# A change to a kernel

A Trainium2 kernel in raw Bass. Each change is traced through the code before it is run; then its result is given, and at the end why.

## The inputs

From the reference program:

~~~python
D_MODEL = 1024
BATCH = 1
SEQ = 256
DEPTH = 2
DEC_BATCH = 8
DEC_SEQ = 8
PAST_LEN = 2048
PAGE_SIZE = 128
GM_WIDTH = 1024
GM_GROUPS = 4
GM_GROUP_DIM = GM_WIDTH // GM_GROUPS
GM_CHUNK = 128
HG_HEADS = 8
HG_DK = 128
HG_DV = 128
HG_WIDTH = HG_HEADS * HG_DK
HG_CHUNK = 64
D_FF = 2816
N_EXPERTS = 8
TOP_K = 2
D_FF_EXPERT = 2816
N_DENSE = (DEPTH + 1) // 2
N_MOE = DEPTH // 2
IN_COLS = 2 * GM_WIDTH + 4 * HG_WIDTH + 2 * D_MODEL
EPS = 1e-6
kernel_name = "hybrid_gmlp_hgrn2_decoder_step"
_drawn_inputs = setup_inputs
def setup_inputs(seed: int = 0) -> dict:
    key = jax.random.key(seed)
    ks = jax.random.split(key, 40)
    nrm = lambda k, shape, s: jax.random.normal(k, shape, jnp.float32) * s
    d = D_MODEL
    return {
        "x_prompt": nrm(ks[0], (BATCH, SEQ, d), 1.0),
        "x_sample": nrm(ks[1], (DEC_BATCH, DEC_SEQ, d), 1.0),
        "c_prompt": nrm(ks[2], (BATCH, d), 1.0),
        "c_sample": nrm(ks[3], (DEC_BATCH, d), 1.0),
        "state_hgrn": nrm(ks[4], (DEPTH, DEC_BATCH, HG_HEADS, HG_DK, HG_DV), 0.5),
        "w_in": nrm(ks[5], (DEPTH, d, IN_COLS), d ** -0.5),
        "gm_ln_w": 1.0 + nrm(ks[6], (DEPTH, GM_WIDTH), 0.02),
        "gm_ln_b": nrm(ks[7], (DEPTH, GM_WIDTH), 0.02),
        "gm_ws": nrm(ks[8], (DEPTH, GM_GROUPS, GM_CHUNK, GM_CHUNK), GM_CHUNK ** -0.5),
        "gm_bs": 1.0 + nrm(ks[9], (DEPTH, GM_GROUPS, GM_CHUNK), 0.02),
        "hg_lb_raw": nrm(ks[10], (DEPTH, HG_WIDTH), 0.5),
        "hg_norm_w": 1.0 + nrm(ks[11], (DEPTH, HG_DV), 0.02),
        "w_branch_a": nrm(ks[12], (DEPTH, GM_WIDTH, d), GM_WIDTH ** -0.5),
        "w_branch_b": nrm(ks[13], (DEPTH, HG_WIDTH, d), HG_WIDTH ** -0.5),
        "w_out": nrm(ks[14], (DEPTH, d, d), d ** -0.5),
        "w_ada": nrm(ks[15], (DEPTH, d, 6 * d), 0.5 * d ** -0.5),
        "b_ada": nrm(ks[16], (DEPTH, 6 * d), 0.02),
        "norm_pre_mix": 1.0 + nrm(ks[17], (DEPTH, d), 0.02),
        "norm_post_mix": 1.0 + nrm(ks[18], (DEPTH, d), 0.02),
        "norm_pre_ffn": 1.0 + nrm(ks[19], (DEPTH, d), 0.02),
        "norm_post_ffn": 1.0 + nrm(ks[20], (DEPTH, d), 0.02),
        "w_ffn_gate": nrm(ks[21], (N_DENSE, d, D_FF), d ** -0.5),
        "w_ffn_up": nrm(ks[22], (N_DENSE, d, D_FF), d ** -0.5),
        "w_ffn_down": nrm(ks[23], (N_DENSE, D_FF, d), D_FF ** -0.5),
        "w_router": nrm(ks[24], (N_MOE, d, N_EXPERTS), d ** -0.5),
        "b_router": nrm(ks[25], (N_MOE, N_EXPERTS), 0.01),
        "w_exp_gate": nrm(ks[26], (N_MOE, N_EXPERTS, d, D_FF_EXPERT), d ** -0.5),
        "w_exp_up": nrm(ks[27], (N_MOE, N_EXPERTS, d, D_FF_EXPERT), d ** -0.5),
        "w_exp_down": nrm(ks[28], (N_MOE, N_EXPERTS, D_FF_EXPERT, d), D_FF_EXPERT ** -0.5),
    }
def setup_inputs(seed=0):
    import zlib
    import numpy as np
    out = dict(_drawn_inputs(seed))
    spreads = {}
    factors = {'gm_ln_w': 7.736,
     'gm_ln_b': 8.885,
     'gm_bs': 10.394,
     'hg_norm_w': 3.793,
     'norm_post_mix': 2.731,
     'norm_post_ffn': 3.095,
     'b_router': 2.852}
    for name, (base, spread) in spreads.items():
        noise = np.random.default_rng([zlib.crc32(name.encode()), seed]).standard_normal(out[name].shape)
        drawn = base * np.exp(spread * noise) if base else spread * noise
        out[name] = __import__('jax').numpy.asarray(drawn.astype(out[name].dtype))
    for name, factor in factors.items():
        out[name] = (out[name] * factor).astype(out[name].dtype)
    return out
~~~

## The kernel

This version passes the check below. Parts that the changes do not touch are left out, as marked.

~~~python
from contextlib import ExitStack
import numpy as np
import concourse.bass as bass
from concourse import mybir
F32 = mybir.dt.float32
F32R = mybir.dt.float32r
I32 = mybir.dt.int32
U8 = mybir.dt.uint8
U32 = mybir.dt.uint32
ALU = mybir.AluOpType
ACT = mybir.ActivationFunctionType
AX = mybir.AxisListType
P = 128
D = 1024
# ... lines 15 to 17 left out
TS = NS * LS
T = TP + TS
SEQS = 1 + NS
TT = 3
# ... lines 22 to 24 left out
KF = FF // P
NE = 8
DEPTH = 2
EPS = 1e-6
CW = 256
LEVELS = [1, 2, 4, 8, 16, 32, 64]
ADA_TILES = 6 * KD
EXTRA = 4
JOBS = NE + EXTRA
GROUPS = [(0, 512), (1024, 512), (2048, 384)]
GPAIRS = KD * len(GROUPS)
PAIRS = GPAIRS + KF // 2
HI_RING, RAW_RING = 5, 7
AHEAD = 2
def side_units():
    units = {p: [] for p in range(PAIRS)}
    for d in range(KD):
# ... lines 42 to 48 stand in the diff
        number += len(units[p])
# ... lines 50 to 61 stand in the diff
TURNED = {tile_at(k)[0]: s for units in SIDE.values() for s, what, k in units if what == "turn"}
PARTS = ["f", "q", "v", "i", "u", "g", "A", "ga", "gb", "B", "O"]
COL = {"u": 0, "v": 1024, "q": 2048, "f": 3072, "i": 4096, "g": 5120, "ga": 6144, "gb": 7168}
RIDES = {("ga", 0): [(0, "o", 0), (9, "norm", 0)],
         ("ga", 1): [(0, "o", 1), (4, "within", 0), (9, "norm", 1)],
         ("ga", 2): [(0, "o", 2), (4, "read", 0), (9, "norm", 2), (10, "step", 0), (12, "step", 1)],
         ("ga", 3): [(0, "o", 3), (4, "read", 1), (9, "norm", 3), (10, "step", 2), (12, "step", 3)],
         ("gb", 0): [(0, "read", 2), (4, "step", 4), (6, "step", 5), (8, "read", 3), (12, "step", 6), (14, "step", 7)],
         ("gb", 1): [(0, "read", 4), (4, "step", 8), (6, "step", 9), (8, "read", 5), (12, "step", 10), (14, "step", 11)],
         ("gb", 2): [(0, "read", 6), (4, "read", 7), (8, "spread", 0), (9, "spread", 1), (10, "step", 12), (12, "step", 13),
# ... lines 72 to 84 left out
ADA_GROUPS = [(0, SC1), (0, SH1), (0, G1), (0, SH2), (0, SC2), (0, G2),
# ... lines 86 to 92 left out
def weight_units():
    units, places, ends, rows_at, turn_at = [], {}, {}, {}, {}
# ... lines 95 to 123 left out
C_ID, C_IOTA, C_TRI, C_UPPER, C_SEQ, C_IOTA8, C_N = 0, 128, 256, 384, 512, 520, 528
# ... lines 125 to 144 left out
class Seen:
    def __init__(self, eng):
        self.eng, self.n = eng, {}
    def next(self, sem):
        self.n[id(sem)] = self.n.get(id(sem), 0) + 1
        self.eng.wait_ge(sem, self.n[id(sem)])
# ... lines 151 to 154 left out
    def step(self, ins, sem):
        ins.then_inc(sem, 1)
        self.next(sem)
def build(nc, a, out):
    ctx = ExitStack()
    with ctx:
        sems = {}
        def sem(name):
            if name not in sems:
                sems[name] = ctx.enter_context(nc.semaphore(name))
            return sems[name]
        low = (nc.sbuf_base + 31) // 32 * 32
        def at(name, shape, dt, offset):
            return nc.alloc_sbuf_tensor_at(name, shape, dt, offset=low + offset, align_bytes=16)
        RING = 0
        O_X = 73728
        O_H1 = O_X + 10240
# ... lines 172 to 176 left out
        O_I = O_K + 10240
# ... lines 178 to 183 left out
        SC = at("sc", [P, 2560], F32, RING + 57344)
# ... lines 185 to 191 left out
        X = at("x", [P, KD, T], F32, O_X)
# ... lines 193 to 217 left out
        PAUSE_O = [[O_I, O_I + 4096, O_I + 8192, O_V, O_F, O_F + 4096, O_F + 8192, O_V + 4096],
                   [O_H1, O_H1 + 4096, O_H1 + HLB, O_H1 + HLB + 4096, O_H2, O_H2 + 4096, O_H2 + HLB, O_H2 + HLB + 4096]]
# ... lines 220 to 224 left out
        PRH = at("prh", [P, KF, T], F32R, O_F)
        PRL = at("prl", [P, KF, T], F32R, O_F + 4 * KF * T)
# ... lines 227 to 234 stand in the diff
        GTH = at("gth", [P, KF, P], F32R, O_I)
        GTL = at("gtl", [P, KF, P], F32R, O_I + 11264)
        PM = at("pm", [P, TT, P], F32R, O_I + 22528)
# ... lines 238 to 244 stand in the diff
        YEH = at("yeh", [P, D], F32R, O_R + 10752)
        PTS = at("pts", [P, T], F32R, O_R + 14848)
        SPARE = at("spare", [P, 1], F32, O_R + 2304)
        R0 = O_R + 320
        LG = at("lg", [P, TT, NE], F32, R0)
        TOPV = at("topv", [P, TT, 8], F32, R0 + 96)
        TOPI = at("topi", [P, TT, 8], U32, R0 + 192)
# ... lines 252 to 260 left out
        WJ = at("wj", [P, TT, JOBS + 1], F32, R0 + 1376)
        OH = at("oh", [P, 3, NE], F32, R0 + 1568)
        JT = at("jt", [P, TT, NE], F32, R0 + 1696)
        XI = at("xi", [1, 8], I32, R0 + 1824)
        XF = at("xf", [P, 8], F32, R0 + 1856)
        o = O_M
        CF = at("cf", [P, C_N], F32, o)
# ... lines 268 to 288 left out
        T1 = at("t1", [P, 2, 2, T], F32, o + 13536)
        BGS = at("bgs", [P, T], F32, O_A + 7680)
# ... lines 291 to 296 stand in the diff
        for l in range(DEPTH):
            for p in PARTS:
                src = {"A": a["w_branch_a"], "B": a["w_branch_b"], "O": a["w_out"]}.get(p, a["w_in"])
                wide[l, p] = (src[l].rearrange("(k p) n -> p k n", p=P), COL.get(p, 0))
# ... lines 301 to 308 left out
        ada_made, rows_out, turned = sem("ada_made"), sem("rows_out"), sem("turned")
        aux_in, aux_out = sem("aux_in"), sem("aux_out")
# ... lines 311 to 314 left out
        m_raw = [sem(f"m_raw{n}") for n in range(RAW_RING)]
        m_hi, m_lo, m_used = sem("m_hi"), sem("m_lo"), sem("m_used")
# ... lines 317 to 322 stand in the diff
        def hm_unit(t, k, number):
            n = P if k < 4 else TS
            return t[0:n, k // 2, 512 * (k % 2):512 * (k % 2) + 512], PS[0:n, 4 + number % 2, :]
# ... lines 326 to 333 left out
        mark = {}
        block = ctx.enter_context(nc.Block())
        @block.sync
        def _(sp):
# ... lines 338 to 341 left out
            def load_unit(n):
                kind, what = UNITS[n]
                if kind == "ada":
                    g, k = what
                    l, part = ADA_GROUPS[g]
                    src = ada_src[l][:, k:k + 1, part * D:(part + 1) * D]
                else:
                    c, part = what
                    if GU_BASE <= c < DOWN_BASE:
                        i, j = (c - GU_BASE) // 2, (c - GU_BASE) % 2
                        src = (gate_src, up_src)[j][:, 4 * part:4 * part + 4, i * CW:(i + 1) * CW]
                    elif DOWN_BASE <= c < DOWN_BASE + 4:
                        k = c - DOWN_BASE
                        src = down_src[:, 4 * part:min(4 * part + 4, KF), k * CW:(k + 1) * CW]
                    else:
# ... lines 357 to 359 left out
                        src = w[:, 4 * part:4 * part + 4, c0 + k * CW:c0 + (k + 1) * CW]
                if n >= RAW_UNITS:
                    sp.wait_ge(unit_used, n - RAW_UNITS + 1)
                sp.dma_start(RAW[:, n % RAW_UNITS, 0:unit_columns(n)].rearrange("p (k n) -> p k n", k=src.shape[1]),
                             src).then_inc(raw_in[n % RAW_UNITS], 16)
            last = (ENDS[BASE[0, "gb"] + 3], ENDS[DOWN_BASE - 1], ENDS[BASE[1, "gb"] + 3])
            for n in range(len(UNITS)):
                load_unit(n)
                for s in range(3):
                    first = last[s] + RAW_UNITS - 1
                    if n == first and s != 1:
                        sp.wait_ge(sem("on_made"), s // 2 + 1)
# ... lines 372 to 374 left out
            def load_job(job, e, first=False):
# ... lines 376 to 378 left out
                for n in range(PAIRS):
                    if not (first and n < RAW_RING):
                        sp.wait_ge(m_used, job * PAIRS + (n - RAW_RING + 1))
                    for j in range(2):
                        if n < GPAIRS:
                            (c0, w), k = GROUPS[n // KD], n % KD
                            src = (g, u)[j][:, k:k + 1, c0:c0 + 2 * w]
                        else:
                            w, kf = 512, 2 * (n - GPAIRS) + j
                            src = d[:, kf:kf + 1, :]
                        sp.dma_start(MRAW[:, n % RAW_RING, 2 * w * j:2 * w * (j + 1)].unsqueeze(1),
                                     src).then_inc(m_raw[n % RAW_RING], 16)
            sp.wait_ge(unit_used, len(UNITS))
            sp.wait_ge(psum_out, CHUNKS)
            load_job(0, 0, first=True)
            with sp.Fori(1, NE) as job:
                load_job(job, job)
            sp.wait_ge(sem("routed"), 1)
            extra = sp.value_load(XI[0:1, 4:5], min_val=0, max_val=EXTRA)
            with sp.Fori(0, EXTRA) as k:
                with sp.If(k < extra):
                    e = sp.value_load(XI[0:1, bass.ds(k, 1)], min_val=0, max_val=NE - 1)
                    load_job(k + NE, e)
            for n in range(HI_RING):
# ... lines 403 to 408 stand in the diff
            V = nc.vector
            made_lo = [0]
            def lo_until(n):
                while made_lo[0] < min(n, len(SPLIT)):
# ... lines 413 to 415 left out
                    V.tensor_tensor(WLO[:, u % RAW_UNITS, 0:w], RAW[:, u % RAW_UNITS, 0:w],
                                    WHI[:, h % HI_UNITS, 0:w].bitcast(F32), ALU.subtract).then_inc(lo_made, 1)
                    made_lo[0] += 1
            def modulation(g, bank=7):
# ... lines 420 to 428 left out
                ins.then_inc(ada_made, 1)
# ... lines 430 to 438 left out
            def aux():
                see.next(aux_in)
                x[0] += 1
                return 4 + (x[0] - 1) % 2
            def st(ins):
                see.step(ins, dve_step)
# ... lines 445 to 447 left out
            def stats_dve(n, size, tiles, rows=P):
# ... lines 449 to 453 left out
                see.step(V.reciprocal(RSTD[0:rows, 0:n], RST[0:rows, 0:n]), dve_step if rows == P else sem("heads_rstd"))
# ... lines 455 to 460 left out
            def pre_norm_dve(l, w, shift, scale, parts, with_stats=True, lows=None):
# ... lines 462 to 464 left out
                dve.wait_ge(ada_made, max(made_group(l, shift), made_group(l, scale)))
# ... lines 466 to 596 left out
            for l in range(DEPTH):
# ... lines 598 to 612 left out
                def scores(level, units):
                    for k in range(units):
                        b = aux()
                        if k < 4:
                            src = PS[:, b, :].rearrange("p (h t) -> p h t", h=4)
                            dst = SC[:, k * 512:(k + 1) * 512].rearrange("p (h t) -> p h t", h=4)
                            m = CM[:, level:level + 1, :].broadcast_to([P, 4, P])
                        else:
                            src = PS[0:TS, b, :].rearrange("p (h t) -> p h t", h=8)
                            dst = SC[0:TS, 2048:2560].rearrange("p (h t) -> p h t", h=8)
# ... lines 623 to 625 left out
                def level_scores(n):
                    m = LEVELS[n]
                    for k in range(2):
                        b = aux()
                        src = PS[:, b, :].rearrange("p (h t b i) -> p t h b i", h=4, t=2, i=m)
                        for t in range(2):
                            u = 2 * t + k
                            dst = SC[:, u * 512:(u + 1) * 512].rearrange("p (h b two i) -> p h b two i", h=4, two=2, i=m)
# ... lines 634 to 638 left out
                    if m < LS:
                        b = aux()
                        src = PS[0:TS, b, :].rearrange("p (h b two i) -> p h b two i", h=8, two=2, i=m)
                        dst = SC[0:TS, 2048:2560].rearrange("p (h b two i) -> p h b two i", h=8, two=2, i=m)
# ... lines 643 to 855 left out
                for d in range(0, KD, 2):
                    see.next(sem("h_hi"))
                    V.tensor_tensor(v3(H1L)[:, d:d + 2, :], HT[:, d:d + 2, :], v3(H1H)[:, d:d + 2, :].bitcast(F32),
                                    ALU.subtract).then_inc(sem("o_lo"), 1)
                after(c)
                for k in range(4):
# ... lines 862 to 871 left out
                    see.next(sem("merged_hi"))
# ... lines 873 to 911 left out
            def m_lo_part(job, n):
                w = 4 * GROUPS[n % PAIRS // KD][1] if n % PAIRS < GPAIRS else 2 * D
                dve.wait_ge(m_hi, job * PAIRS + (n + 1))
                V.tensor_tensor(MLO[:, n % RAW_RING, 0:w], MRAW[:, n % RAW_RING, 0:w],
                                MHI[:, n % HI_RING, 0:w].bitcast(F32), ALU.subtract).then_inc(m_lo, 1)
            def choose(job):
# ... lines 918 to 933 stand in the diff
            dve.wait_ge(sem("wr_in"), 32)
            see.next(sem("lg_in"))
            V.tensor_tensor(LG[:, 0:2, :], PS[:, 0, 0:16].rearrange("p (t e) -> p t e", e=8),
                            BR[:, :].unsqueeze(1).broadcast_to([P, 2, NE]), ALU.add)
# ... lines 938 to 945 left out
            V.tensor_tensor(PR[:, :, 0:1], TOPV[:, :, 1:2], TOPV[:, :, 0:1], ALU.subtract).then_inc(sem("top_made"), 1)
            io = CF[:, C_IOTA8:C_IOTA8 + 8].unsqueeze(1).broadcast_to([P, TT, NE])
            V.tensor_tensor(S1[:, :, :], io, TOPF[:, :, 0:1].broadcast_to([P, TT, NE]), ALU.is_equal)
# ... lines 949 to 956 stand in the diff
            st(V.tensor_tensor(PR[:, :, 3:4], PR[:, :, 0:1], PR[:, :, 2:3], ALU.mult))
            V.tensor_tensor(S1[:, :, :], S1[:, :, :], PR[:, :, 2:3].broadcast_to([P, TT, NE]), ALU.mult)
            st(V.tensor_tensor(S2[:, :, :], S2[:, :, :], PR[:, :, 3:4].broadcast_to([P, TT, NE]), ALU.mult))
            st(V.tensor_tensor(WT[:, :, :], S1[:, :, :], S2[:, :, :], ALU.add))
            see.next(sem("pos_in"))
# ... lines 962 to 966 left out
            V.tensor_copy(POSJ[:, :, 0:NE], POS[:, :, :])
            V.tensor_copy(WJ[:, :, 0:NE], WT[:, :, :])
# ... lines 969 to 979 stand in the diff
                elif part <= EXTRA:
                    extra_table(part - 1)
                else:
                    st(V.tensor_copy(XF[:, 4:5], CNT[:, 5, NE - 1:NE]))
                    V.tensor_copy(XI[0:1, 0:5], XF[0:1, 0:5]).then_inc(sem("routed"), 1)
                    see.next(sem("routed"))
            def first_table():
                V.tensor_scalar(CNT[:, 1, :], CNT[:, 0, :], float(P), None, ALU.is_gt)
                st(V.tensor_scalar(CNT[:, 2, :], CNT[:, 0, :], float(2 * P), None, ALU.is_gt))
# ... lines 989 to 1007 left out
            def job_dve(job, first=False):
                for p in range(PAIRS):
# ... lines 1010 to 1020 left out
                    if p == PAIRS - 1:
                        for h in range(2):
                            dve.wait_ge(y_hi, job * 2 + (h + 1))
                            ins = V.scalar_tensor_tensor(YEL[:, 512 * h:512 * h + 512], PS[:, DOWN_BANKS[h], :], SW[:, 0:1],
                                                         YEH[:, 512 * h:512 * h + 512].bitcast(F32),
# ... lines 1026 to 1031 stand in the diff
                            dve.wait_ge(m_aux_in, job * JAUX + (s + 1))
                            V.tensor_tensor(SA[:, k, :], SA[:, k, :], PS[:, bank, 0:T], ALU.add)\
                                .then_inc(m_aux_out, 1)
                        elif what == "turn":
                            f0, nf = tile_at(k)
                            dve.wait_ge(gt_hi, job * 6 + (k + 1))
                            V.tensor_tensor(GTL[:, f0:f0 + nf, :],
                                            PS[:, bank, 0:nf * P].rearrange("p (k n) -> p k n", k=nf),
                                            GTH[:, f0:f0 + nf, :].bitcast(F32), ALU.subtract)\
                                .then_inc(m_aux_out, 1)
                        elif what == "place":
                            dve.wait_ge(m_aux_in, job * JAUX + (s + 1))
# ... lines 1044 to 1050 stand in the diff
                        tables(TABLE_PAIRS[p])
            job_dve(0, first=True)
            with dve.Fori(1, NE) as job:
                job_dve(job)
            dve.wait_ge(sem("routed"), 1)
            extra = dve.value_load(XI[0:1, 4:5], min_val=0, max_val=EXTRA)
            with dve.Fori(0, EXTRA) as k:
# ... lines 1058 to 1063 stand in the diff
                dve.wait_ge(m_aux_in, extra * JAUX + (NE * JAUX + d + 1))
                V.tensor_tensor(SA[:, d, :], SA[:, d, :], PS[:, 4 + d % 2, 0:T], ALU.add).then_inc(m_aux_out, 1)
                if d >= 2:
# ... lines 1067 to 1073 left out
            for t in range(TT):
                dve.wait_ge(sem("y_in"), TT + t + 1)
                n = P if t < 2 else TS
                V.tensor_copy(XTM[0:n, t, 512:1024], PS[0:n, 4 + t, :]).then_inc(sem("y_out"), 1)
        @block.scalar
        def _(act):
            see = Seen(act)
            A = nc.scalar
            made_hi = [0]
            def hi_until(n):
                while made_hi[0] < min(n, len(SPLIT)):
# ... lines 1085 to 1089 left out
                    A.activation(WHI[:, h % HI_UNITS, 0:w], RAW[:, u % RAW_UNITS, 0:w], ACT.Copy).then_inc(hi_made, 1)
                    made_hi[0] += 1
            def rows_done(at_):
                if at_ in ROWS_AT and ROWS_AT[at_][1] == KD - 2:
                    act.wait_ge(unit_used, ROWS_AT[at_][2] + 2)
                    A.activation(ROWS[:, :], PS[:, 7, 0:CW], ACT.Copy).then_inc(rows_out, 1)
# ... lines 1096 to 1099 left out
            def square(src):
                if nsq[0] >= 4:
                    act.wait_ge(sq_used, nsq[0] - 3)
                A.activation(square_slot(nsq[0]), src, ACT.Square).then_inc(sq_made, 1)
# ... lines 1104 to 1107 left out
            def out_chunk(c, k):
# ... lines 1109 to 1114 left out
                if k < 3:
                    A.activation(SA[:, 2 * k:2 * k + 2, :], PS[:, 2 * j:2 * j + 2, 0:T], ACT.Copy).then_inc(psum_out, 1)
                else:
                    see.next(sem("gate_made"))
# ... lines 1119 to 1179 left out
            for l in range(DEPTH):
# ... lines 1181 to 1196 left out
                def mixed_tiles(n):
                    m = LEVELS[n]
                    act.wait_ge(sem("level_made"), 8 * l + n + 1)
                    for t in range(2):
                        src, dst = (x_.rearrange("p h (b two i) -> p h b two i", two=2, i=m)[:, :, :, t]
# ... lines 1202 to 1274 left out
                for k in range(4):
# ... lines 1276 to 1278 left out
                    if k == 2:
                        act.wait_ge(aux_out, mark["read", l, NS - 1])
# ... lines 1281 to 1284 left out
                    if k == 3:
                        act.wait_ge(sem("on_made"), l + 1)
                        act.wait_ge(aux_out, mark["spread", l, 3])
                        for d in range(0, KD, 2):
                            A.activation(v3(H1H)[:, d:d + 2, :], HT[:, d:d + 2, :], ACT.Copy).then_inc(sem("h_hi"), 1)
# ... lines 1290 to 1293 left out
                for k in range(4):
# ... lines 1295 to 1298 left out
                    A.activation(v3(H2H)[:, 2 * k:2 * k + 2, :], SA[:, 2 * k:2 * k + 2, :],
                                 ACT.Copy).then_inc(sem("merged_hi"), 1)
# ... lines 1301 to 1306 left out
                if l == 0:
                    pause_rows(0)
                    states_stored(act, 0)
                    for i in range(11):
                        for j in range(2):
# ... lines 1312 to 1315 left out
                            A.activation(T1[:, j], banks(j), (ACT.Silu, ACT.Copy)[j]).then_inc(psum_out, 1)
                            hi_next(c)
                        act.wait_ge(sem("ffn_prod"), i + 1)
                        A.activation(PRH[:, 2 * i:2 * i + 2, :], T2[:, :, :], ACT.Copy).then_inc(sem("ffn_hi"), 1)
# ... lines 1320 to 1323 left out
                        out_chunk(c, k)
                    square_x(2)
# ... lines 1326 to 1332 stand in the diff
                if n >= HI_RING:
                    act.wait_ge(m_used, job * PAIRS + (n - HI_RING + 1))
# ... lines 1335 to 1342 stand in the diff
            m_hi_part(0, 0)
            m_hi_part(0, 1)
            see.next(sem("top_made"))
            A.activation(PR[:, :, 0:1], PR[:, :, 0:1], ACT.Exp).then_inc(sem("top_exp"), 1)
            hm_high(4)
# ... lines 1348 to 1354 stand in the diff
                for p in range(PAIRS):
                    if p < GPAIRS and p % KD == KD - 1:
# ... lines 1357 to 1361 left out
                    if p == PAIRS - 1:
                        act.wait_ge(m_used, job * PAIRS + PAIRS)
                        for h in range(2):
                            A.activation(YEH[:, 512 * h:512 * h + 512], PS[:, DOWN_BANKS[h], :], ACT.Copy,
                                         scale=SW[:, 0:1]).then_inc(y_hi, 1)
                    m_hi_part(job, p + HI_RING)
                    for s, what, k in SIDE[p]:
                        if what == "turn":
                            f0, nf = tile_at(k)
                            act.wait_ge(m_aux_in, job * JAUX + (s + 1))
# ... lines 1372 to 1379 stand in the diff
            extra = act.value_load(XI[0:1, 4:5], min_val=0, max_val=EXTRA)
            with act.Fori(0, EXTRA) as k:
                with act.If(k < extra):
                    job_act(k + NE)
            for d in range(KD):
                act.wait_ge(m_aux_out, extra * JAUX + (NE * JAUX + AHEAD + d + 1))
                square(SA[:, d, :])
            root(T)
            for t in range(TT):
                n = P if t < 2 else TS
                act.wait_ge(sem("y_in"), t + 1)
                A.activation(XTM[0:n, t, 0:512], PS[0:n, (0, 1, 3)[t], :], ACT.Copy).then_inc(sem("y_out"), 1)
        @block.gpsimd
        def _(pool):
            see = Seen(pool)
            small = sem("small_in")
            pool.dma_start(CF[:, :], a["const_f"]).then_inc(small, 16)
# ... lines 1397 to 1403 left out
            see.step(pool.memset(MARK[:, :], 0.0), sem("mark_zero"))
# ... lines 1405 to 1407 left out
            pool.wait_ge(ada_made, FIRST_GROUPS)
# ... lines 1409 to 1411 left out
            see.next(sem("mask_made"))
            for l in range(DEPTH):
# ... lines 1414 to 1417 left out
                pool.dma_start(LNW[:, :], a["gm_ln_w"][l:l + 1, :].broadcast_to([P, D])).then_inc(sem("ln_in"), 16)
                pool.dma_start(LNB[:, :], a["gm_ln_b"][l:l + 1, :].broadcast_to([P, D])).then_inc(sem("ln_in"), 16)
                pool.dma_start(WSR[:, :, :], a["gm_ws"][l].rearrange("g t s -> t g s")).then_inc(ws_in, 16)
                pool.dma_start(WSRR[:, :, :], a["gm_ws_r"][l].rearrange("g t s -> t g s")).then_inc(ws_in, 16)
                see.next(sem("wsrs_zero"))
# ... lines 1423 to 1427 left out
                see.step(pool.memset(BGS[:, :], 0.0), sem("bs_zero"))
                for g in range(G4):
# ... lines 1430 to 1433 left out
                    pool.dma_start(BGS[32 * g:32 * g + 2, TP:T].rearrange("p (s t) -> p s t", s=NS),
                                   row[:, 0:LS].unsqueeze(1).broadcast_to([2, NS, LS])).then_inc(bs_in, 16)
                see.step(pool.memset(IT[TS:P, 2, :], 0.0), sem("it_zero"))
# ... lines 1437 to 1441 left out
                see.next(sem("v_ready"))
                pool.dma_start(out["v"][l].rearrange("s t d -> (s t) d"), VT[0:TS, 2, :]).then_inc(sem("v_stored"), 16)
                pool.wait_ge(sem("level_made"), 8 * l + 2)
                see.step(pool.memset(KTM[TS:P, 2, :], 0.0), sem("ktm_zero"))
                def load_state(s):
                    t, place = state(s)
# ... lines 1448 to 1451 left out
                    elif s == 3:
                        pool.wait_ge(aux_out, mark["o", l, 3])
                    else:
                        pool.wait_ge(sem(f"st_stored{place}"), 16 * (2 * l + 1))
                    pool.dma_start(t, a["state_hgrn"][l, s].rearrange("h k v -> k h v"))\
                        .then_inc(sem(f"st_in{place}"), 16)
                pool.wait_ge(aux_out, mark["s2", l])
                pool.dma_start(out["sp"][l, 0].rearrange("h k v -> k h v"), ST[:, 1]).then_inc(sem("sp_stored"), 16)
                for s in range(3):
                    load_state(s)
                for s in range(NS):
                    if s + 3 < NS:
                        load_state(s + 3)
                    t, place = state(s)
                    pool.wait_ge(aux_out, mark["st", l, 2 * s + 1])
                    pool.dma_start(out["ss"][l, s].rearrange("h k v -> k h v"), t)\
                        .then_inc(sem(f"st_stored{place}"), 16)
# ... lines 1469 to 1486 stand in the diff
            x = [0]
            counts = {"norms": 0, "sq": 0}
            def aux():
                if x[0] >= 2:
                    pe.wait_ge(aux_out, x[0] - 1)
                x[0] += 1
                return 4 + (x[0] - 1) % 2
            def stat(first, last, n=T, src=None):
# ... lines 1495 to 1510 left out
            def warm(n, bank):
                for _ in range(n):
                    M.matmul(PS[:, bank, 0:T], ONES[:, :], CF[:, 0:T], start=True, stop=True)
# ... lines 1514 to 1521 left out
            def rows_unit(u, k, bank):
                pe.wait_ge(raw_in[u % RAW_UNITS], 16 * (u // RAW_UNITS + 1))
                rows(RAW[:, u % RAW_UNITS, :], k, bank).then_inc(unit_used, 1)
# ... lines 1525 to 1529 left out
            def modulation(c, part):
                if (c, part) in TURN_AT:
                    turn(TURN_AT[c, part], ROWS, 7)
                if (c, part) in ROWS_AT:
                    g, k, u = ROWS_AT[c, part]
                    if k == 0:
                        pe.wait_ge(ada_made, g)
# ... lines 1537 to 1582 left out
            def tokens(parts, l):
                def one(c, j, n):
                    def place(t):
# ... lines 1586 to 1885 left out
            def hm(i):
# ... lines 1887 to 1893 left out
            pe.wait_ge(sem("hs_made"), mark["hs"])
# ... lines 1895 to 1912 left out
            warm(3, 2)
            pe.wait_ge(sem("sel_made"), 1)
            for t in range(TT + 1):
# ... lines 1916 to 1918 left out
                if t < TT:
                    ins = M.matmul(o_, CF[:, C_TRI:C_TRI + P], SEL[:, t, :], start=(t == 0), stop=True)
# ... lines 1921 to 1945 stand in the diff
                    pe.wait_ge(m_lo, job * PAIRS + (p + 1))
                def gate_up(p, halves):
                    g, k, w = p // KD, p % KD, GROUPS[p // KD][1]
                    hi_, lo_ = pair(p)
                    for i in halves:
                        for j in range(2):
                            s = slice((2 * j + i) * w, (2 * j + i + 1) * w)
                            o_ = PS[:, GROUP_BANKS[g][2 * i + j], 0:w]
                            M.matmul(o_, XEH[:, k, :], hi_[:, s], start=(k == 0), stop=False)
# ... lines 1955 to 1964 left out
                for p in range(PAIRS):
# ... lines 1966 to 1970 left out
                    elif p < GPAIRS and p % KD == 1:
# ... lines 1972 to 1974 left out
                        else:
                            pe.wait_ge(y_made, job + 1)
# ... lines 1977 to 1980 left out
                    else:
                        kfs = range(2 * (p - GPAIRS), 2 * (p - GPAIRS) + 2)
                        for kf in kfs:
                            if kf == 0:
                                pe.wait_ge(prod_made, job * 6 + 4)
                            if kf in TURNED:
                                pe.wait_ge(m_aux_out, job * JAUX + (AHEAD + 1 + TURNED[kf]))
# ... lines 1988 to 1999 left out
                    for s, what, k in SIDE[p]:
                        bank = 4 + s % 2
                        pe.wait_ge(m_aux_out, job * JAUX + (AHEAD + s - 1))
                        if what == "combine":
                            pe.wait_ge(y_made, job + 1)
                            ins = combine(k, bank)
                        elif what == "turn":
                            pe.wait_ge(prod_made, job * 6 + (k + 1))
                            for m in range(tile_at(k)[1]):
                                ins = M.transpose(PS[:, bank, m * P:(m + 1) * P], SG[:, k % 2, m * P:(m + 1) * P], ident)
                        elif what == "place":
# ... lines 2011 to 2025 stand in the diff
            extra = pe.value_load(XI[0:1, 4:5], min_val=0, max_val=EXTRA)
# ... lines 2027 to 2033 stand in the diff
                pe.wait_ge(m_aux_out, extra * JAUX + (NE * JAUX + AHEAD + d - 1))
                combine(d, 4 + d % 2).then_inc(m_aux_in, 1)
            stats()
            warm(13, 7)
# ... lines 2038 to 2061 left out
    outs = {name: nc.dram_tensor("out_" + name, shape, F32, kind="ExternalOutput").ap()
            for name, shape in OUTPUTS.items()}
# ... lines 2064 to 2068 left out
~~~

## The check

Each version is built for the chip and then run in the instruction-level simulator with its race detector on. The run must end, and the outputs must be finite and agree with the reference within bounds. A version can fail by a data race, a semaphore race, a deadlock, NaN or inf, wrong values, a read of memory that it has not written, or a refusal by the build. The simulator fills memory that was never written with NaN and refuses most reads of bytes that still belong to an earlier tile. The race detector takes semaphore waits and drains, with what follows from them, as order. Queue order serves between TensorE's matmuls and transposes, except in the row-tile case below; on another engine it does not order a compute instruction's write after an earlier compute instruction's read, whatever the distance. It also counts as data races, when nothing orders them, two engines on one PSUM bank and 32-partition quadrant, reads included; two matmuls from different row tiles of one tiling mode into one bank and quadrant; and two Pool instructions in which different Q7 cores both read or both write the same 16 partitions, the cores being counted from each operand's start partition. A wait on an engine's compute instruction covers its earlier compute instructions. Most reads of SBUF or PSUM bytes last written under another tensor's name are refused, padding included.

## Change 1, to the kernel above

~~~diff
--- before.py
+++ after.py
@@ -42,7 +42,8 @@
         units[d + 2].append(("combine", d))
     for t, p in enumerate((10, 11, 18, 19, 26, 27)):
         units[p].append(("turn", t))
-    units[13] += [("place", 0), ("weigh", 0)]
+    units[13].append(("place", 0))
+    units[16].append(("pick", 0))
     plan, number = {}, 0
     for p in range(PAIRS):
         plan[p] = [(number + i, what, k) for i, (what, k) in enumerate(units[p])]
@@ -50,12 +51,12 @@
     return plan, number
 SIDE, JAUX = side_units()
 assert JAUX % 2 == 0
-GATHERS = {30: 0, 31: 1, 32: 2, 33: 3}
+FILLS = {28: 0, 30: 1}
 HM_ORDER = [4, 5, 0, 2, 1, 3]
 TABLE_PAIRS = {17: 0, 19: 1, 21: 2, 23: 3, 25: 4, 28: 5}
 GROUP_BANKS = [(0, 1, 2, 3), (6, 7, 2, 3), (0, 1, 6, 7)]
 DOWN_BANKS = (2, 3)
-GATHER_BANKS = (0, 1, 6, 7)
+FILL_BANKS = (6, 7)
 def tile_at(t):
     c0, w = GROUPS[t // 2]
     return (c0 + w * (t % 2)) // P, w // P
@@ -227,8 +228,8 @@
         XTM = at("xtm", [P, TT, D], F32, O_I)
         CT = at("ct", [SEQS, D], F32, O_Q)
         VR = at("vr", [P, 2, P], F32, O_K)
-        HMH = at("hmh", [P, TT, D], F32R, O_H1)
-        HML = at("hml", [P, TT, D], F32R, O_H1 + 12288)
+        HMF = at("hmf", [P, TT, D], F32, O_H1)
+        XG = at("xg", [P, D], F32, O_H1 + 12288)
         XEH = at("xeh", [P, KD, P], F32R, O_H1 + 24576)
         XEL = at("xel", [P, KD, P], F32R, O_H1 + 28672)
         HT2 = at("ht2", [P, KD, T], F32, O_I)
@@ -238,7 +239,9 @@
         O_R = RING + 8 * D * RAW_RING
         WR = at("wr", [P, KD, NE], F32, O_R)
         BR = at("br", [P, NE], F32, O_R + 256)
-        WC = at("wc", [P, TT], F32, O_R + 288)
+        WC = at("wc", [P, TT, 2], F32, O_R + 2320)
+        IW = at("iw", [P, 2], F32, O_R + 2352)
+        IDX = at("idx", [P, 1], U32, O_R + 2368)
         SW = at("sw", [P, 1], F32, O_R + 304)
         SG = at("sg", [P, 2, 512], F32, O_R + 2560)
         YEL = at("yel", [P, D], F32R, O_R + 6656)
@@ -291,6 +294,7 @@
         BGSR = at("bgsr", [P, T], F32R, O_A + 8960)
         SECOND = at("second", [P, 1], F32, o + 19296)
         assert low + o + 19300 <= nc.sbuf_usable_end, (low + o + 18656, nc.sbuf_usable_end)
+        HD = nc.dram_tensor("h_rows", [T + 1, D], F32).ap()
         PS = ctx.enter_context(nc.psum_tensor("ps", [P, 8, 512], F32))
         ident = CF[:, C_ID:C_ID + P]
         wide = {}
@@ -317,6 +321,7 @@
         gate_out, prod_made, y_made = sem("gate_out"), sem("prod_made"), sem("y_made")
         m_aux_in, m_aux_out, p_made, gt_hi = sem("m_aux_in"), sem("m_aux_out"), sem("p_made"), sem("gt_hi")
         m_tile, xe_in, xe_out, y_hi = sem("m_tile"), sem("xe_in"), sem("xe_out"), sem("y_hi")
+        xe_hi, idx_made, xg_in, hd_stored = sem("xe_hi"), sem("idx_made"), sem("xg_in"), sem("hd_stored")
         def chunks(base, n, body):
             for k in range(n):
                 body(base + k, k % 2, k)
@@ -403,6 +408,10 @@
                 sp.wait_ge(m_used, extra * PAIRS + (NE * PAIRS + n - RAW_RING + 1))
                 for j in range(2):
                     sp.dma_start(MRAW[:, n, D * j:D * (j + 1)], wg[0, 0:P, 0:D]).then_inc(m_raw[n], 16)
+            sp.wait_ge(sem("y_out"), 2 * TT)
+            sp.dma_start(out["yp"][0].rearrange("(t p) d -> p t d", p=P), XTM[:, 0:2, :]).then_inc(sem("y_stored"), 16)
+            sp.dma_start(out["ys"].rearrange("s t d -> (s t) d"), XTM[0:TS, 2, :]).then_inc(sem("y_stored"), 16)
+            sp.wait_ge(sem("y_stored"), 32)
         @block.vector
         def _(dve):
             see = Seen(dve)
@@ -918,16 +927,15 @@
                 for t in range(TT):
                     V.tensor_scalar(PM[:, t, :], CF[:, C_IOTA:C_IOTA + P], POSJ[:, t, bass.ds(job, 1)], None,
                                     ALU.is_equal)
-                V.tensor_copy(WC[:, :].unsqueeze(2), WJ[:, :, bass.ds(job, 1)]).then_inc(p_made, 1)
+                V.tensor_copy(WC[:, :, 0:1], WJ[:, :, bass.ds(job, 1)]).then_inc(p_made, 1)
+            def picked(src):
+                see.step(V.tensor_copy(IW[:, :], src), sem("iw_made"))
+                V.tensor_copy(IDX[:, :], IW[:, 1:2]).then_inc(idx_made, 1)
+            def low_fill(k, number):
+                dve.wait_ge(xe_hi, number + 1)
+                V.tensor_tensor(XEL[:, 4 * k:4 * k + 4, :], PS[:, FILL_BANKS[k], :].rearrange("p (k n) -> p k n", k=4),
+                                XEH[:, 4 * k:4 * k + 4, :].bitcast(F32), ALU.subtract).then_inc(xe_out, 1)
             mark["hm"] = x[0]
-            def hm_low(i):
-                aux()
-                dst, src = hm_unit(HML, HM_ORDER[i], x[0] - 1)
-                see.next(sem("hm_hi"))
-                V.tensor_tensor(dst, src, hm_unit(HMH, HM_ORDER[i], 0)[0].bitcast(F32), ALU.subtract)\
-                    .then_inc(aux_out, 1)
-            for i in range(4):
-                hm_low(i)
             st(V.memset(LG[:, :, :], 0.0))
             m_lo_part(0, 0)
             m_lo_part(0, 1)
@@ -949,8 +957,11 @@
             st(V.tensor_tensor(S2[:, :, :], io, TOPF[:, :, 1:2].broadcast_to([P, TT, NE]), ALU.is_equal))
             st(V.tensor_tensor(SEL[:, :, :], S1[:, :, :], S2[:, :, :], ALU.add))
             see.step(V.memset(SEL[TS:P, 2, :], 0.0), sem("sel_made"))
-            hm_low(4)
-            hm_low(5)
+            st(V.tensor_tensor(XG[:, 0:P], ident, CF[:, C_IOTA:C_IOTA + P], ALU.mult))
+            st(V.tensor_reduce(IW[:, 1:2], XG[:, 0:P], AX.X, ALU.add))
+            for t in range(TT):
+                ins = V.tensor_scalar(WC[:, t, 1:2], IW[:, 1:2], float(1 + P * t), None, ALU.add)
+            st(ins)
             see.next(sem("top_exp"))
             st(V.tensor_scalar(PR[:, :, 1:2], PR[:, :, 0:1], 1.0, None, ALU.add))
             st(V.reciprocal(PR[:, :, 2:3], PR[:, :, 1:2]))
@@ -969,11 +980,15 @@
             V.memset(POSJ[:, :, JOBS:], -1.0)
             st(V.memset(WJ[:, :, JOBS:], 0.0))
             choose(0)
+            dve.wait_ge(sem("pick_in"), 1)
+            picked(PS[:, 3, 0:2])
             pause_turned(2)
             m_lo_part(0, 2)
             m_lo_part(0, 3)
             dve.wait_ge(m_aux_out, 2)
             V.memset(SW[:, :], 0.0).then_inc(y_made, 1)
+            for k in range(2):
+                low_fill(k, k)
             def tables(part):
                 if part == 0:
                     first_table()
@@ -1026,6 +1041,12 @@
                                                          ALU.mult, ALU.subtract)
                         ins.then_inc(y_made, 1)
                     m_lo_part(job, p + HI_RING - 1)
+                    if p == 0:
+                        dve.wait_ge(sem("iw_made"), 1)
+                        dve.wait_ge(y_made, job + 1)
+                        V.tensor_copy(SW[:, :], IW[:, 0:1])
+                    if p - 1 in FILLS:
+                        low_fill(FILLS[p - 1], job * 2 + (2 + FILLS[p - 1]))
                     for s, what, k in SIDE[p]:
                         bank = 4 + s % 2
                         if what == "combine":
@@ -1044,7 +1065,9 @@
                             V.tensor_copy(PTS[:, :], PS[:, bank, 0:T]).then_inc(m_aux_out, 1)
                         else:
                             dve.wait_ge(m_aux_in, job * JAUX + (s + 1))
-                            V.tensor_copy(SW[:, :], PS[:, bank, 0:1]).then_inc(m_aux_out, 1)
+                            V.tensor_copy(IW[:, :], PS[:, bank, 0:2]).then_inc(m_aux_out, 1)
+                            dve.wait_ge(m_aux_out, job * JAUX + (AHEAD + s + 1))
+                            V.tensor_copy(IDX[:, :], IW[:, 1:2]).then_inc(idx_made, 1)
                     if p == 14:
                         choose(job + 1)
                     if first and p in TABLE_PAIRS:
@@ -1058,6 +1081,8 @@
                 with dve.If(k < extra):
                     job_dve(k + NE)
             dve.wait_ge(m_aux_out, extra * JAUX + (NE * JAUX + AHEAD))
+            dve.wait_ge(xe_out, extra * 2 + (NE * 2 + 2))
+            V.tensor_copy(SPARE[:, 0:1], SW[:, :]).then_inc(idx_made, EXTRA)
             gate_dve(1, 48, G2)
             sq0 = nsq[0]
             for d in range(KD):
@@ -1326,7 +1351,12 @@
             states_stored(act, 1)
             def hm_high(i):
                 act.wait_ge(aux_in, mark["hm"] + i + 1)
-                A.activation(*hm_unit(HMH, HM_ORDER[i], mark["hm"] + i), ACT.Copy).then_inc(sem("hm_hi"), 1)
+                A.activation(*hm_unit(HMF, HM_ORDER[i], mark["hm"] + i), ACT.Copy).then_inc(aux_out, 1)
+                if i in (1, 5):
+                    act.wait_ge(aux_out, mark["hm"] + i + 1)
+                    for t in ((2,), (0, 1))[i // 5]:
+                        n = P if t < 2 else TS
+                        act.dma_start(HD[1 + P * t:1 + P * t + n, :], HMF[0:n, t, :]).then_inc(hd_stored, 16)
             def m_hi_part(job, n):
                 w = 4 * GROUPS[n % PAIRS // KD][1] if n % PAIRS < GPAIRS else 2 * D
                 act.wait_ge(m_raw[n % RAW_RING], job * (32 * (PAIRS // RAW_RING)) + 32 * (n // RAW_RING + 1))
@@ -1335,8 +1365,8 @@
                 A.activation(MHI[:, n % HI_RING, 0:w], MRAW[:, n % RAW_RING, 0:w], ACT.Copy).then_inc(m_hi, 1)
             def gathered(k, number):
                 act.wait_ge(xe_in, number + 1)
-                A.activation((XEH, XEL)[k // 2][:, 4 * (k % 2):4 * (k % 2) + 4, :],
-                             PS[:, GATHER_BANKS[k], :].rearrange("p (k n) -> p k n", k=4), ACT.Copy).then_inc(xe_out, 1)
+                A.activation(XEH[:, 4 * k:4 * k + 4, :],
+                             PS[:, FILL_BANKS[k], :].rearrange("p (k n) -> p k n", k=4), ACT.Copy).then_inc(xe_hi, 1)
             for i in range(4):
                 hm_high(i)
             pause_rows(2)
@@ -1348,7 +1378,7 @@
             hm_high(5)
             for n in range(2, HI_RING):
                 m_hi_part(0, n)
-            for k in range(4):
+            for k in range(2):
                 gathered(k, k)
             def job_act(job):
                 A.activation(SPARE[:, 0:1], ONES[:, 0:1], ACT.Silu)
@@ -1372,8 +1402,8 @@
                             A.activation(GTH[:, f0:f0 + nf, :],
                                          PS[:, 4 + s % 2, 0:nf * P].rearrange("p (k n) -> p k n", k=nf), ACT.Copy)\
                                 .then_inc(gt_hi, 1)
-                    if p in GATHERS:
-                        gathered(GATHERS[p], job * 4 + (4 + GATHERS[p]))
+                    if p in FILLS:
+                        gathered(FILLS[p], job * 2 + (2 + FILLS[p]))
             with act.Fori(0, NE) as job:
                 job_act(job)
             act.wait_ge(sem("routed"), 1)
@@ -1469,18 +1499,19 @@
             pool.wait_ge(unit_used, len(UNITS))
             pool.dma_start(WR[:, :, :], a["w_router"][0].rearrange("(k p) e -> p k e", p=P)).then_inc(sem("wr_in"), 16)
             pool.dma_start(BR[:, :], a["b_router"][0:1, :].broadcast_to([P, NE])).then_inc(sem("wr_in"), 16)
-            for t in (HMH[TS:P, 2, :], HML[TS:P, 2, :]):
-                see.step(pool.memset(t.bitcast(F32), 0.0), sem("hm_zero"))
             for t in (YEH, PTS, YEL):
                 see.step(pool.memset(t[:, :].bitcast(F32), 0.0), sem("pool_step"))
             pool.wait_ge(x_ready, 3 * KD)
             pool.memset(SA[:, :, :], 0.0).then_inc(m_aux_out, 2)
-            pool.wait_ge(sem("y_out"), 2 * TT)
-            pool.dma_start(out["yp"][0].rearrange("(t p) d -> p t d", p=P), XTM[:, 0:2, :]).then_inc(sem("y_stored"), 16)
-            pool.dma_start(out["ys"].rearrange("s t d -> (s t) d"), XTM[0:TS, 2, :]).then_inc(sem("y_stored"), 16)
+            pool.dma_start(HD[0:1, :], YEL[0:1, :].bitcast(F32)).then_inc(sem("zero_row"), 16)
+            pool.wait_ge(sem("zero_row"), 16)
+            pool.wait_ge(hd_stored, 16 * TT)
+            for job in range(NE + EXTRA + 1):
+                pool.wait_ge(idx_made, job + 1)
+                pool.indirect_dma_start(XG[:, :], None, HD, bass.IndirectOffsetOnAxis(IDX[:, 0:1], 0)).then_inc(xg_in, 16)
+            pool.wait_ge(xg_in, 16 * (NE + EXTRA + 1))
             pool.wait_ge(sem("v_stored"), 32)
             states_stored(pool, 1)
-            pool.wait_ge(sem("y_stored"), 32)
         @block.tensor
         def _(pe):
             M = nc.tensor
@@ -1921,25 +1952,28 @@
             ins.then_inc(sem("pos_in"), 1)
             warm(5, 2)
             pe.wait_ge(aux_out, x[0])
-            pe.wait_ge(sem("hm_zero"), 2)
-            def gather(k):
+            def fill(k):
                 for d in range(4):
-                    s = slice((4 * (k % 2) + d) * P, (4 * (k % 2) + d + 1) * P)
-                    for t in range(TT):
-                        ins = M.matmul(PS[:, GATHER_BANKS[k], d * P:(d + 1) * P], (HMH, HML)[k // 2][:, t, s], PM[:, t, :],
-                                       start=(t == 0), stop=(t == TT - 1))
+                    s = slice((4 * k + d) * P, (4 * k + d + 1) * P)
+                    ins = M.transpose(PS[:, FILL_BANKS[k], d * P:(d + 1) * P], XG[:, s], ident)
                 ins.then_inc(xe_in, 1)
+            def pick(out_):
+                for t in range(TT):
+                    ins = M.matmul(out_, PM[:, t, :].bitcast(F32), WC[:, t, :], start=(t == 0), stop=(t == TT - 1))
+                return ins
             def combine(d, bank):
                 o_, s = PS[:, bank, 0:T], slice(d * P, (d + 1) * P)
                 M.matmul(o_, YEH[:, s], PTS[:, :], start=True, stop=False)
                 return M.matmul(o_, YEL[:, s], PTS[:, :], start=False, stop=True)
             pe.wait_ge(p_made, 1)
-            for k in range(4):
-                if k == 3:
-                    pe.wait_ge(ada_made, len(ADA_GROUPS))
-                gather(k)
+            pick(PS[:, 3, 0:2]).then_inc(sem("pick_in"), 1)
+            pe.wait_ge(ada_made, len(ADA_GROUPS))
+            warm(8, 2)
+            pe.wait_ge(xg_in, 16)
+            for k in range(2):
+                fill(k)
             def job_pe(job):
-                pe.wait_ge(xe_out, job * 4 + 4)
+                pe.wait_ge(xe_out, job * 2 + 2)
                 def pair(p):
                     return MHI[:, p % HI_RING, :], MLO[:, p % RAW_RING, :]
                 def lo_ready(p):
@@ -2011,15 +2045,14 @@
                             for t in range(TT):
                                 ins = M.transpose(PS[:, bank, t * P:(t + 1) * P], PM[:, t, :].bitcast(F32), ident)
                         else:
-                            for t in range(TT):
-                                ins = M.matmul(PS[:, bank, 0:1], PM[:, t, :].bitcast(F32), WC[:, t:t + 1],
-                                               start=(t == 0), stop=(t == TT - 1))
+                            pe.wait_ge(p_made, job + 2)
+                            ins = pick(PS[:, bank, 0:2])
                         ins.then_inc(m_aux_in, 1)
-                    if p in GATHERS:
-                        if GATHERS[p] == 0:
-                            pe.wait_ge(p_made, job + 2)
+                    if p in FILLS:
+                        if FILLS[p] == 0:
+                            pe.wait_ge(xg_in, job * 16 + 32)
                             pe.wait_ge(prod_made, job * 6 + 6)
-                        gather(GATHERS[p])
+                        fill(FILLS[p])
             with pe.Fori(0, NE) as job:
                 job_pe(job)
             pe.wait_ge(sem("routed"), 1)
@@ -2027,7 +2060,7 @@
             with pe.Fori(0, EXTRA) as k:
                 with pe.If(k < extra):
                     job_pe(k + NE)
-            pe.wait_ge(xe_out, extra * 4 + (NE * 4 + 4))
+            pe.wait_ge(xe_out, extra * 2 + (NE * 2 + 2))
             warm(4, 7)
             pe.wait_ge(y_made, extra + (NE + 1))
             for d in range(KD):
~~~

### Trace

1. Hunks in order.
- Side units: "weigh" at pair 13 becomes "pick" at pair 16; `FILLS = {28: 0, 30: 1}`, `FILL_BANKS = (6, 7)`.
- SBUF: `HMF`, `XG` replace `HMH`, `HML`; `WC` moves and widens; new `IW`, `IDX`.
- New DRAM `HD` [T+1, D]; semaphores `xe_hi`, `idx_made`, `xg_in`, `hd_stored`.
- SP takes over the final stores.
- DVE: `picked`, `low_fill`; `hm_low` removed; row numbers into `WC[:, t, 1:2]`; `SW` copied from `IW` at p == 0; pick writes `IW`, `IDX`; final `idx_made` += `EXTRA`.
- ACT: `hm_high` writes `HMF`, increments `aux_out`, stores to `HD`; `gathered` writes `XEH`.
- Pool: zero row, indirect gathers into `XG`.
- PE: `fill` transposes, `pick` matmuls, changed counts.

2. Space. Offsets from `O_R`: `SPARE` 2304–2308, `WC` 2320–2344, `IW` 2352–2360, `IDX` 2368–2372, `SG` from 2560. All are disjoint and 16-aligned. The last table, `XF`, ends at 320 + 1856 + 32 = 2208. `XG` spans `O_H1` + 12288 to + 16384, between `HMF` and `XEH`. Nothing overlaps.

3. Side numbering. JAUX = 8 + 6 + 1 + 1 = 16. Combines sit at pairs 2–9 (s 0–7), turns at 10, 11 (s 8, 9), place at 13 (s 10), pick at 16 (s 11, bank 5), turns at 18, 19, 26, 27 (s 12–15). The order of s equals the old one. T = 320, PAIRS = 24 + 11 = 35.

4. `aux_out` handover. ACT now increments once per `hm_high`, six in all, as `hm_low` did. The removed `aux()` calls held DVE waits on `aux_in` and advanced DVE's `x[0]`; `mark["hm"]` is taken before them, and no printed later line calls DVE's `aux()`. With i == 1, units 4 and 5 of `HM_ORDER` (tile 2) are complete at `act.wait_ge(aux_out, mark["hm"] + i + 1)` before the store; with i == 5 tiles 0 and 1 follow. ACT's first increment comes after `aux_in` ≥ mark+1, for which PE waited only `aux_out` ≥ mark−1. Could a DVE increment number mark still be pending? The PE lines of `hm` are left out; the printed `pe.wait_ge(sem("hs_made"), mark["hs"])` waits on a semaphore whose incrementer is not printed.

5. Indices. `XG[:, 0:P] = ident * iota`, reduced, gives the partition number p; `WC[:, t, 1]` = p + 1 + 128t, which is the `HD` row of token 128t + p. An empty slot sums to 0, the zero row, written from `YEL` after its memset step and awaited by `zero_row`. `pool.wait_ge(hd_stored, 16 * TT)` waits for the full 48. `choose` was safe for rows 64–127 of tile 2 before, when they met zeroed `HMH`; the lines building `POS` are left out.

6. `idx_made` counting. Increments: `picked` gives 1, each job's pick adds 1, the tail adds 4. Pool waits 1..13. With extra = 0: 9 after job 7, then 13. With extra = e: 9 + e, then 13 + e. No wait starves. Could wait 10 be met by different increments? DVE produces them in order, so the crossing increment is fixed per run. Trailing gathers run back to back into `XG` with no wait between them: at extra = 0, loop trips job = 9, 10, 11, 12 all pass at once after the +4, and each writes all of `XG`. The Trainium skill, "DMA: Bandwidth & Descriptors", states that DMAs on one queue are not ordered and only the completion semaphore orders them. The loop has no `xg_in` wait. Write-after-write on `XG` is unordered whenever extra ≤ 2. With 640 assignments over 8 experts (mean 80, capacity 128), extra is probably small. This race lies at the kernel's end.

7. `XG` in steady state. Gather n+1 (job j, p = 16) overwrites `XG` read by the earlier fills. DVE's `IDX` copy follows `m_aux_in` ≥ 16j + 12, incremented by the pick matmul, which follows those transposes on PE; a wait covers earlier instructions. Fills follow `xg_in` ≥ 16j + 32. The rewrite of `IDX` against the previous gather's read: PE waited on `xg_in` before that fill, then pick, so the chain holds. DVE's scratch use of `XG` precedes `picked`'s `iw_made` step. Closed by those waits.

8. `SW` rewrite at p == 0. `dve.wait_ge(y_made, job + 1)` covers the memset or the previous `scalar_tensor_tensor`, which waited on `y_hi`, so ACT's read of `SW` is covered too. The copy carries no increment, but later `m_lo` increments cover it, and ACT waits `m_used` ≥ 35(j+1), downstream of them. DVE's own read at p = 34 follows `y_hi`, same chain.

9. `IW` rewrite at p = 16 after the read at p == 0 on the same engine. Is there a wait? `m_aux_in` ≥ 16j + 12: PE waited on `m_lo` for pairs after 0 and on `m_aux_out` from DVE combines, issued after the copy. That closes it. For job 0 the `IDX` copy in `picked` is covered likewise.

10. `WC` and `PM`. `choose(job + 1)` at p == 14 rewrites `PM`, last read by place (s 10), which DVE awaited through `m_aux_in`. `WC[:, :, 0:1]` was last read by the previous pick, also awaited. PE's pick waits `p_made` ≥ job + 2. Place at 13 of job j uses the `PM` of job j. Consistent.

11. Banks 6, 7 in jobs. Fill 0 at p = 28 waits `prod_made` ≥ 6j + 6, freeing group 2's banks. ACT reads after `xe_in`, DVE after `xe_hi`, so the readers are serial. The next job's PE waits `xe_out` ≥ 2j + 4. `XEH`/`XEL` were last read at p = 23, before the fills on PE. Counts: prologue 2, then 2 per job, ending 18 + 2e as the tail waits.

12. Prologue. `pick(PS[:, 3, 0:2])`: of the earlier users of bank 3 (lines left out in part), any that DVE reads before `choose(0)` is covered by `p_made`. DVE's read in `picked` against job 0's write to bank 3: PE waited `xg_in` ≥ 16, downstream of `idx_made`. `warm(8, 2)` writes bank 2 after `p_made`. Deadlock? PE waits `ada_made`, produced in `pause_turned(2)` after `picked`, which needs only `pick_in`, already issued. ACT's `gathered` waits `xe_in`, after its `hm_high(5)` stores. No cycle.

13. Legality. An fp32-to-uint32 `tensor_copy`, fp32 matmul with two columns, fp32 transposes and ACT-issued DMAs fit their engines; the indirect DMA is on GpSimd. `SPARE` tail write by DVE against ACT's write in `job_act`: `xe_out` follows `xe_hi` from ACT's last job, which covers it.

14. Weighing. Counts, banks and steady-state chains close on printed waits. The trailing gathers of step 6 write the same `XG` bytes with no completion wait between them; they also share `xg_in`, but only the final total is awaited. The forecast is a data race on `XG`, unless three or more extra jobs run or the detector treats one queue as ordered.

Verdict before the run: it fails with a data race (chance of passing: 30 in 100).

### Result

The version failed with a data race.

~~~text
RaceCondition: Single-core race (core 0)
WRITE(xg_112) without proper synchronization with prior op WRITE(xg_112) that updates xg_in to 176, but this WRITE only waited on xg_in >= 160. Both are SDMA packets (numbered per (queue, engine) ring, over the whole run, in the order their producers registered them): prior is packets on SWDGE queue 0 (qPoolDynamic) engines 0,1,2,3,4,5,6,7,8,9,10,11,12,13,14,15 (#106 on engine 0); current is packets on SWDGE queue 0 (qPoolDynamic) engines 0,1,2,3,4,5,6,7,8,9,10,11,12,13,14,15 (#107 on engine 0): same ring (engine 0), but no packet from #106 up to (not including) #107 carries DMB or WB, and a b [cut]
Prior Instruction I-6942 :  PL DMACopy out=[dt.float32@xg_112_set:[[1024, 128], [1, 1024]]] in=[dt.float32@h_rows_set:[[1024, 321], [1, 1024]], dt.uint32@idx_123_set:[[1, 128], [1, 1]], R[Pool_last_index_6940]] queue=qPoolDynamic mode=Copy oob_is_err=True cce_op=AluOpType.bypass single_packet=False ant_dge_precooked=False  update:S[xg_in]+=16
Current Instruction I-6946 :  PL DMACopy out=[dt.float32@xg_112_set:[[1024, 128], [1, 1024]]] in=[dt.float32@h_rows_set:[[1024, 321], [1, 1024]], dt.uint32@idx_123_set:[[1, 128], [1, 1]], R[Pool_last_index_6944]] queue=qPoolDynamic mode=Copy oob_is_err=True cce_op=AluOpType.bypass single_packet=False ant_dge_precooked=False  update:S[xg_in]+=16
~~~

## Trying a fix

Step 6 found it. `xg_in` 176 belongs to gather 11, the prior write; 160 is the current write's wait, the last PE fill wait with one extra job. Gather 12 needs gather 11's completion. Waiting after each gather supplies it for every `extra`; the message is cut.

~~~diff
--- before.py
+++ after.py
@@ -1510,5 +1510,5 @@
                 pool.wait_ge(idx_made, job + 1)
                 pool.indirect_dma_start(XG[:, :], None, HD, bass.IndirectOffsetOnAxis(IDX[:, 0:1], 0)).then_inc(xg_in, 16)
-            pool.wait_ge(xg_in, 16 * (NE + EXTRA + 1))
+                pool.wait_ge(xg_in, 16 * (job + 1))
             pool.wait_ge(sem("v_stored"), 32)
             states_stored(pool, 1)
~~~

Each gather now starts only after its predecessor has landed, and the last trip waits for 208, as the replaced line did. Pool waits only for its own DMA, so no cycle arises. Semaphore totals and space stay as they were. The run had reached the trailing gathers; what remains is the tail: the SP stores, left-out users of the `XG` bytes and the values. That risk looks small. Chance of passing: 88 in 100.

The patched version passed the check.

The patched version passes: the added waits order all thirteen gathers into `XG`, which cures the fault. The wait is real order and keeps the whole change. Up to the tail's increment it repeats what TensorE's `xg_in` waits already give through `idx_made`. The inputs fix `extra`, so other counts of extra jobs rest on the code. The patched version was not run on a chip.

## Why change 1 failed

The rule comes from the Trainium skill, "DMA: Bandwidth & Descriptors": sharing a queue does not order the writes of two DMAs; the completion semaphore does.

Before the change no DMA gathered these rows: TensorE gathered from the resident `HMH` and `HML` by matmuls.

On the printed lines only the checker objects: the trailing gathers use the same `IDX` and `HD`, write identical bytes, and no printed line reads `XG` afterwards (chip not run).

The trace in hindsight. Step 6 decided it, naming the +4 increment, the missing `xg_in` wait and the bound extra ≤ 2. Its "extra is probably small" was a guess, which the message's counts bear out; its worked case, extra = 0, likely was not the one run. Step 14's doubt is settled: the detector does not take a shared queue as order between two writes. Steps 4, 5, 11 and 12 rested in part on left-out lines (`hm`, `POS`, `gate_up`, bank 3, `pause_turned`); the patched version passes the simulator with those lines unchanged.

To carry over. When a fixed-count DMA loop is drained by one bulk semaphore increment for skipped jobs, count how many trips that increment releases together, and check that each trip writing the same buffer is ordered after the previous DMA's full completion count, by its own wait or through another engine's.
